# A change to a kernel

A Trainium2 kernel in raw Bass. Each change is traced through the code before it is run; then its result is given, and at the end why.

## The inputs

From the reference program:

~~~python
D_MODEL = 1024
BATCH = 1
SEQ = 512
DEPTH = 1
GRID_W = 64
CTX_LEN = 256
N_MIX_GROUPS = 4
D_GROUP = D_MODEL // N_MIX_GROUPS
D_MIX = N_MIX_GROUPS * D_GROUP
A_HEADS = 4
A_QK = 32
A_V = D_GROUP // A_HEADS
Q_BLOCK = 128
ROPE_BASE = 10000.0
B_HEADS = 4
B_DIM = D_GROUP // B_HEADS
WIN_R = 8
WIN_C = 16
POOL_SIZES = (2, 4, 8, 16)
POOL_CH = D_GROUP // len(POOL_SIZES)
HY_CH = D_GROUP
HY_ORDER = 2
HY_SHORT = 3
HY_BANDS = 16
HY_EMB = 1 + 2 * HY_BANDS
HY_HIDDEN = 64
HY_SIN_FREQ = 1.0
HY_MIN_DECAY = math.log(1e-2) / 1.5
HY_MAX_DECAY = math.log(1e-2) / 0.3
D_IN = 2 * A_HEADS * 2 * A_QK + A_HEADS * A_V + 3 * B_HEADS * B_DIM + D_GROUP + (HY_ORDER + 1) * HY_CH
N_EXPERTS = 16
N_EXPERT_GROUPS = 4
TOPK_GROUPS = 1
TOP_K = 2
D_EXPERT = 512
EPS = 1e-6
F32 = jnp.float32
DEPTH_2 = 2
N_META = 16
BLOCK = 128
META_PAD = BLOCK - N_META
RMS_EPS = 1e-6
NEG_INF = -1e30
LRU_WIDTH = D_MODEL // 2
LRU_HEADS = 8
LRU_BLOCK_W = LRU_WIDTH // LRU_HEADS
CONV_W = 4
LRU_C = 8.0
def setup_inputs(seed=0):
    out = dict(first_inputs(seed))
    for name, value in second_inputs(seed + 1).items():
        if name != "x":
            out[name + "_2"] = value
    return out
def setup_inputs(seed=0):
    import zlib
    import numpy as np
    out = dict(_drawn_inputs(seed))
    spreads = {}
    factors = {'a_lambda': 8.0,
     'b_rpb': 8.0,
     'mix_norm_ab_2': 3.708,
     'lru_b_a_2': 44.077,
     'lru_b_i_2': 32.54,
     'q_norm_2': 8.0,
     'k_norm_2': 8.0,
     'attn_sinks_2': 200.0,
     'mix_norm_ret_2': 75.863,
     'lru_conv_b_2': 4.927,
     'ffn_norm_2': 8.0}
    for name, (base, spread) in spreads.items():
        noise = np.random.default_rng([zlib.crc32(name.encode()), seed]).standard_normal(out[name].shape)
        drawn = base * np.exp(spread * noise) if base else spread * noise
        out[name] = jnp.asarray(drawn.astype(out[name].dtype))
    for name, factor in factors.items():
        out[name] = (out[name] * factor).astype(out[name].dtype)
    return out
~~~

## The kernel

This version passes the check below. Parts that the changes do not touch are left out, as marked.

~~~python
import math
from contextlib import ExitStack
import concourse.bass as bass
from concourse import mybir
ALU = mybir.AluOpType
ACT = mybir.ActivationFunctionType
AX_X = mybir.AxisListType.X
F32 = mybir.dt.float32
U32 = mybir.dt.uint32
I32 = mybir.dt.int32
P = 128
D = 1024
KT = D // P
S = 512
C = 256
META = 16
T2 = META + S
HALF2 = T2 // 2
NKEY = C + S
ST = S // P
NKT = NKEY // P
GRID = 64
WIN_R, WIN_C = 8, 16
HEADS = 4
DH = 64
# ... lines 26 to 30 left out
LAM_INIT = 0.8 - 0.6 * math.exp(0.0)
# ... lines 32 to 37 left out
RING = 12
TILE = 1024
# ... lines 40 to 54 left out
START, N_TILES = {}, 0
for _name, _n in STREAM:
    START[_name] = N_TILES
# ... lines 58 to 70 left out
    at, out = 0, {}
# ... lines 72 to 76 left out
    def __init__(self, banks, order, after, released, order_step=0, free_step=0):
        self.bank, self.banks, self.order, self.after, self.released = banks[0], banks, order, after, released
# ... lines 79 to 81 left out
        self.order = 0
        self.releases = [0] * 8
        self.last = [None] * 8
        self.turn = 0
    def take(self, *banks):
        after = sorted({self.last[b] for b in banks if self.last[b] is not None})
        first = banks[0]
        self.releases[first] += 1
        p = Product(banks, self.order, after, self.releases[first])
        for b in banks:
            self.last[b] = (first, self.releases[first])
        self.order += 1
        return p
    def many(self, n, banks=tuple(range(8))):
        out = []
        for _ in range(n):
# ... lines 98 to 105 left out
        for bank in set(pattern):
# ... lines 107 to 109 left out
    def settle(self):
        waits = sorted({x for x in self.last if x is not None})
        self.last = [(b, self.releases[b]) if self.releases[b] else None for b in range(8)]
        self.turn = 0
        return waits
# ... lines 115 to 123 left out
        self.turn = 0
# ... lines 125 to 135 left out
def plan():
# ... lines 137 to 147 left out
        r["hy_f", o] = b.many(4)
        r["hy_i", o] = b.many(2)
# ... lines 150 to 171 stand in the diff
    r["rank"], = b.many(1)
    r["slots"], = b.many(1)
    r["before_jobs"] = b.settle()
# ... lines 175 to 191 left out
    for n, halves in ((0, 2), (1, 1)):
# ... lines 193 to 197 left out
        if n == 0:
# ... lines 199 to 204 left out
            heads = [[b.take(seven_banks(j)[i]) for j in range(2)] for i in (P1, P2)]
            tails = [[b.take(x) for x in seven_banks(j)[P6:]] for j in range(2)]
# ... lines 207 to 213 stand in the diff
    if t == 0:
        return [(0, 0, META)]
# ... lines 216 to 220 left out
def swa_chunks(t):
# ... lines 222 to 224 left out
    if t >= 2:
        chunks += [(META + P, P, t)]
# ... lines 227 to 238 stand in the diff
    c_off, c_n = offsets(CONST)
    f_off, f_n = offsets(FILTER)
    with ExitStack() as ctx:
        def sb(name, *shape):
            return ctx.enter_context(nc.sbuf_tensor(name, [P, *shape], F32))
        def sem(name):
            return ctx.enter_context(nc.semaphore(name))
        ring = sb("ring", RING, TILE)
        x = sb("residual", KT, T2)
        h_flat = sb("normed", KT * NKEY)
        mix = sb("mixed", KT, T2)
# ... lines 250 to 252 left out
        tiny = sb("tiny", 640)
        arena = sb("arena", 23552)
        ps = ctx.enter_context(nc.psum_tensor("products", [P, 8, 512], F32))
        h1 = h_flat[:, :].rearrange("p (k t) -> p k t", k=KT)
        h2 = h_flat[:, 0:KT * T2].rearrange("p (k t) -> p k t", k=KT)
        def par(name):
            o, n = s_off[name]
            return small[:, o:o + n]
# ... lines 261 to 263 left out
        def piece(of, at, *shape):
            n = math.prod(shape)
            v = of[:, at:at + n]
            if len(shape) == 2:
                v = v.rearrange("p (a b) -> p a b", a=shape[0])
            if len(shape) == 3:
                v = v.rearrange("p (a b c) -> p a b c", a=shape[0], b=shape[1])
            if len(shape) == 4:
                v = v.rearrange("p (a b c e) -> p a b c e", a=shape[0], b=shape[1], c=shape[2])
            return v
        ident, ones, head_ones = con("ident"), con("ones"), con("head_ones")
        eps = tiny[:, 0:1]
        silu_c = piece(tiny, 2, KT, 2)
        mod1 = piece(tiny, 18, 16, 2)
        gain1 = piece(tiny, 50, KT, 2)
        mod2 = tiny[:, 66:98]
# ... lines 280 to 282 left out
        neg_lam = tiny[:, 180:181]
        sub_g = tiny[:, 181:182]
        neg_max = piece(tiny, 182, 2, 4)
        row_sum = piece(tiny, 190, 2, 4)
        row_inv = piece(tiny, 198, 2, 4)
# ... lines 288 to 292 left out
        sink_e = piece(tiny, 264, 2, 4)
        lane = tiny[:, 288:416]
        result_no = tiny[:, 416:424]
# ... lines 296 to 301 stand in the diff
        acc1 = piece(arena, 4096, 2, 2, TILE)
        sq_c = piece(arena, 15352, KT, C)
# ... lines 304 to 321 left out
        bias = piece(arena, 17656, HEADS, 15, GRID)
        rope_a = piece(arena, 21496, 2, S)
        pool_inv = piece(arena, 22520, 2, S)
        pool_w = piece(arena, 17400, 2, P)
        aq = piece(arena, 0, 2, S)
        ak = piece(arena, 1024, 2, NKEY)
# ... lines 328 to 340 stand in the diff
        sq_a = piece(arena, 0, KT, T2)
        rows = piece(arena, 0, ST, D)
# ... lines 343 to 348 left out
        both = piece(arena, 0, ST, D)
# ... lines 350 to 404 left out
        out_t = [piece(arena, 8192 + 2048 * i, 8, S // 2) for i in range(3)]
        out_sums = [piece(arena, 14880, 4, TILE), piece(mix_flat, 0, 4, TILE)]
# ... lines 407 to 412 stand in the diff
        act_step = sem("act_step")
# ... lines 414 to 419 left out
        silu_ready = sem("silu_c_ready")
        squares = sem("squares_ready")
        squares_summed = sem("squares_summed")
        rstd_ready = sem("rstd_ready")
        scaled = sem("h_scaled")
        h_ready = sem("h_ready")
# ... lines 426 to 434 stand in the diff
        rows_stored, places, gather_set, result_set = (sem(n) for n in (
            "token_rows_stored", "places_ready", "gather_indices_set", "result_indices_set"))
        e_landed = [sem(f"expert_tile_in_{i}") for i in range(RING)]
# ... lines 438 to 440 left out
        silu_out, hid_ready = sem("silu_ready"), sem("hidden_ready")
# ... lines 442 to 458 left out
        def bank(p, n=512):
            return ps[:, p.bank, 0:n]
        def wide(p, n):
            return ps[:, p.bank:p.bank + len(p.banks), :].rearrange("p b n -> p (b n)")[:, 0:n]
        def plus(value, step, it):
            return value + it * step if it is not None and step else value
        def ready(eng, p, it=None):
            eng.wait_ge(done, plus(p.order + 1, p.order_step, it))
        def read(eng, p, it=None):
            eng.wait_ge(bank_free[p.bank], plus(p.released, p.free_step, it))
        def read_last(eng, p, turns):
            eng.wait_ge(bank_free[p.bank], p.released + p.free_step * (turns - 1))
        def bcast(ap, axis, n):
            a = ap.unsqueeze(axis)
            shape = list(a.shape)
            shape[axis] = n
            return a.to_broadcast(shape)
# ... lines 476 to 481 left out
        class Steps:
            def __init__(self, eng, step):
                self.eng, self.step, self.n, self.it, self.per = eng, step, 0, None, 0
            def link(self, ins):
                ins.then_inc(self.step, 1)
                self.n += 1
                self.eng.wait_ge(self.step, plus(self.n, self.per, self.it))
# ... lines 489 to 495 left out
        def _(sp):
            mod1_end = START["mod1"] + 16
# ... lines 498 to 512 stand in the diff
                turns = (last - first) // RING
                if turns:
# ... lines 515 to 522 stand in the diff
            before = START["ab"]
            for n in range(RING):
                if n == 3:
                    sp.wait_ge(filter_rest_in, 16)
# ... lines 527 to 531 left out
            for t in range(ST):
                read(sp, r["rows"][2 * t])
                read(sp, r["rows"][2 * t + 1])
                sp.dma_start(token_rows[t * P:(t + 1) * P, :], rows[:, t, :]).then_inc(rows_stored, 16)
            sp.wait_ge(jobs_ready, 1)
# ... lines 537 to 553 left out
            for n in range(before, before + RING):
                sp.dma_start(ring[:, n % RING, :], d["weights"][n]).then_inc(landed[n % RING], 16)
# ... lines 556 to 558 left out
        def _(pool):
# ... lines 560 to 566 left out
            for to, name in ((bias, "bias"), (rope_a, "rope_a"), (pool_inv, "pool_inv"), (pool_w, "pool_w")):
# ... lines 568 to 573 stand in the diff
                pool.wait_ge(passed, before)
# ... lines 575 to 614 left out
        def _(pe):
            made = [0]
            tile_no = [0]
            def fill(p, it=None):
                for b, v in p.after:
                    pe.wait_ge(bank_free[b], plus(v, p.free_step, it))
            def finish(p, ins):
                assert p.order == made[0], (p.order, made[0])
                made[0] += 1
                ins.then_inc(done, 1)
# ... lines 625 to 630 left out
            def begin(ins):
                ins.then_inc(begun, 1)
# ... lines 633 to 776 left out
            def token_major(p, acts, w, n_tok, last, it=None):
                fill(p, it)
                for k in range(KT):
                    m = pe.matmul(ps[0:n_tok, p.bank, :], acts(k), w[k // 2][:, k % 2, :], start=(k == 0), stop=(k == KT - 1))
                    if last and k % 2 == 0:
# ... lines 782 to 846 stand in the diff
                summed_square(sq_a, [r["ms_2"]], [(0, S)], 1)
# ... lines 848 to 887 left out
                def turn():
                    for k in range(KT):
                        m = pe.transpose(ps[:, 2 + k // 4, (k % 4) * P:(k % 4 + 1) * P], job_in[:, k * P:(k + 1) * P], ident)
                        if k % 4 == 3:
                            m.then_inc(e_done, 1)
# ... lines 893 to 969 left out
                def scores(i):
                    t, a = GROUPS[i]
                    q0, nq = swa_queries(t)
                    p = r["swa_s", i]
                    fill(p)
                    for hh in range(4):
                        j, kv = 2 * a + hh // 2, hh % 2
                        o = DH * kv
                        for col, key, n in swa_keys(t):
                            m = pe.matmul(ps[0:nq, hh, col:col + n], qk[o:o + DH, j, q0:q0 + nq], qk[o:o + DH, 4, key:key + n],
                                          start=True, stop=True)
                    finish(p, m)
# ... lines 982 to 1200 left out
        def _(act):
# ... lines 1202 to 1207 left out
            def root(p_list, pieces, out):
                for p, (at, n) in zip(p_list, pieces):
                    ready(act, p)
                    act.activation(out[:, at:at + n], bank(p, n), ACT.Ln, bias=eps).then_inc(bank_free[p.bank], 1)
                for p, (at, n) in zip(p_list, pieces):
                    read(act, p)
                    act.activation(out[:, at:at + n], out[:, at:at + n], ACT.Exp, scale=-0.5).then_inc(rstd_ready, 1)
            def copy(p, out, src, scale=1.0, it=None):
                ready(act, p, it)
                act.activation(out, src, ACT.Copy, scale=scale).then_inc(bank_free[p.bank], 1)
# ... lines 1218 to 1261 left out
            def projections():
                scale = 32 ** -0.5
# ... lines 1264 to 1276 left out
                for t in range(NKT):
                    copy(r["v"][t], vals[:, t], bank(r["v"][t]).rearrange("p (a c) -> p a c", a=2))
# ... lines 1279 to 1301 stand in the diff
                act.wait_ge(mod2_ready, 1)
                for k in range(KT):
                    act.wait_ge(scaled, 2 * KT + k + 1)
                    act.activation(h2[:, k, 0:S], h2[:, k, 0:S], ACT.Identity, bias=mod2[:, 8 + k:9 + k]).then_inc(h_ready, 1)
                read(act, r["router"])
                act.activation(rt[1], rt[0], ACT.Exp).then_inc(route_exp, 1)
                for i, p in enumerate(r["rows"]):
                    copy(p, rows[:, i // 2, (i % 2) * 512:(i % 2 + 1) * 512], bank(p))
            def experts():
                act.wait_ge(jobs_ready, 1)
                n_jobs = act.value_load(n_jobs_i[0:1, 0:1], min_val=MIN_JOBS, max_val=MAX_JOBS)
                def turned(at, it):
                    for h in range(2):
                        act.wait_ge(e_done, plus(at + h, 5, it))
                        act.activation(job_t[:, 4 * h:4 * h + 4], ps[:, 2 + h, :].rearrange("p (k t) -> p k t", k=4), ACT.Copy)\
                           .then_inc(job_turned, 1)
# ... lines 1318 to 1470 left out
        def _(dve):
# ... lines 1472 to 1474 left out
            ts = dve.tensor_scalar
            stt = dve.scalar_tensor_tensor
            def add_square(sq, k, base, w):
                dve.wait_ge(squares, base + k + 1)
                if k > 0:
                    ins = tt_(sq[:, 0, 0:w], sq[:, 0, 0:w], sq[:, k, 0:w], ALU.add)
                    if k == KT - 1:
                        ins.then_inc(squares_summed, 1)
                    else:
                        link(ins)
            def norm(gain, src, dst, n, rs, sem_, root):
                dve.wait_ge(rstd_ready, ROOTS[root])
                for k in range(KT):
                    stt(dst[:, k, 0:n], src[:, k, 0:n], gain[:, k:k + 1], rs, ALU.mult, ALU.mult).then_inc(sem_, 1)
# ... lines 1489 to 1501 stand in the diff
                            if last_v:
                                dve.wait_ge(mod_read, i)
                            else:
                                dve.wait_ge(dve_step, first_sum[0])
                            ins = stt(acc, w, silu_c[:, k, v:v + 1], acc, ALU.mult, ALU.add)
                        if last_v:
                            ins.then_inc(mod_read, 1)
                        else:
# ... lines 1510 to 1515 stand in the diff
                dve.wait_ge(small_in, 16)
                dve.wait_ge(silu_ready, 1)
                for i, p in enumerate((r["f_h1"], r["f_h2"])):
# ... lines 1519 to 1523 left out
                    ts(a, bank(p)[0:64], b[0:64], None, ALU.add).then_inc(bank_free[p.bank], 1)
# ... lines 1525 to 1600 left out
            def projections():
# ... lines 1602 to 1605 left out
                for i in range(4):
                    p = r["rope"][i]
                    to = aq[:, i] if i < 2 else ak[:, i - 2, C:]
# ... lines 1609 to 1613 left out
                    dve.wait_ge(roped, i + 1)
# ... lines 1615 to 1621 left out
                for i in range(2):
                    for g in range(2):
                        w = 2 << (2 * i + g)
                        o = DH * g
                        mean = pool_s[2 * i + g][o:o + DH, i, 8 - w // 2:8 - w // 2 + S]
# ... lines 1627 to 1643 stand in the diff
                al = par("a_lambda").rearrange("p (v c) -> p v c", v=4)
# ... lines 1645 to 1693 stand in the diff
                tt_(mod2, ps[:, p.bank, 0:32], par("ada_b")[:, 16:48], ALU.add).then_inc(bank_free[p.bank], 1)
                read(dve, p)
                stt(gain2, mod2[:, 16:24], 1.0, par("norm2_g"), ALU.add, ALU.mult).then_inc(mod2_ready, 1)
                dve.wait_ge(mod2_ready, 1)
                for i, p in enumerate(r["w_out"]):
                    ready(dve, p)
                    xi = x[:, i, META:T2]
                    stt(xi, bank(p), mod2[:, i:i + 1], xi, ALU.mult, ALU.add).then_inc(bank_free[p.bank], 1)
# ... lines 1702 to 1874 left out
                def maxima(i):
                    t, a = GROUPS[i]
                    nq, (col, _, n) = swa_queries(t)[1], swa_keys(t)[-1]
                    mc, mw = SWA_MASKS.get(t, (0, col + n))
                    p = r["swa_s", i]
                    ready(dve, p)
                    s = ps[0:nq, 0:4, 0:col + n]
                    link(tt_(s, s, bcast(swa_mask[0:nq, mc:mc + mw], 1, 4), ALU.add))
                    nm = neg_max[0:nq, i % 2]
                    link(dve.tensor_reduce(nm, s, AX_X, ALU.max, negate=True))
                    link(tt_(nm, nm, neg_sink[0:nq, 4 * a:4 * a + 4], ALU.min))
                    tt_(sink_d[0:nq, i % 2], nm, neg_sink[0:nq, 4 * a:4 * a + 4], ALU.subtract).then_inc(swa_max, 1)
                def take_o(i):
                    t, a = GROUPS[i]
                    q0, nq = swa_queries(t)
                    p = r["swa_o", i]
                    ready(dve, p)
                    dve.tensor_copy(mix[:, 4 + 2 * a:6 + 2 * a, q0:q0 + nq],
                                    ps[:, p.bank, 0:2 * P].rearrange("p (j q) -> p j q", j=2)[:, :, 0:nq]).then_inc(bank_free[p.bank], 1)
# ... lines 1894 to 2215 left out
    head_ones = np.kron(np.eye(2), np.ones((DH, DH)))
# ... lines 2217 to 2223 left out
    earlier = (i[:, None] < i[None, :]).astype(f)
    out["const"] = np.concatenate([np.eye(P), ones, head_ones, swap_a, swap_q, win, falling, earlier], 1)
    inv = 10000.0 ** (-np.arange(8, dtype=f) / 8)
# ... lines 2227 to 2233 left out
    inv = 500000.0 ** (-np.arange(8, dtype=f) / 8)
    a = t[None, :] * inv[r % 8][:, None]
    on = (r < 16)[:, None]
    out["rope_q"] = np.stack([np.where(on, np.cos(a), 1.0), np.where(on, np.where(r < 8, -1, 1)[:, None] * np.sin(a), 0.0)], 1)
    inv = 10000.0 ** (-np.arange(P, dtype=f) / P)
# ... lines 2239 to 2260 left out
    inv = []
    for w in (2, 4, 8, 16):
        inv.append(1.0 / (np.clip(t + w // 2, 0, S) - np.clip(t - w // 2, 0, S)))
    inv = np.repeat(np.stack(inv), DH, 0).reshape(2, P, S).transpose(1, 0, 2)
    out["pool_inv"] = inv
    return {k: np.ascontiguousarray(v, dtype=np.float32) for k, v in out.items()}
def lay_out(x, c, ctx, c_ctx, norm1_g, norm2_g, ada_w, ada_b, w_in, w_out, a_lambda, a_subln_g, b_rpb,
# ... lines 2268 to 2283 left out
    def tiles(w):
        w = np.asarray(w)
        kk, m = w.shape
        return w.reshape(kk // P, P, m // P, P).transpose(2, 1, 0, 3).reshape(m // P, P, kk)
# ... lines 2288 to 2303 left out
    w_in0, w_out0, ada0 = (np.asarray(w)[0] for w in (w_in, w_out, ada_w))
    ada = ada0.reshape(KT, P, 6, TILE).transpose(2, 0, 1, 3).reshape(6 * KT, P, TILE)
# ... lines 2306 to 2312 left out
    ab = np.asarray(ab_w_in_2)[0]
    q_heads = np.array([4 * kv + j for j in range(4) for kv in range(2)])
    q_cols = (q_heads[:, None] * DH + np.arange(DH)).ravel()
    ab_tiles = np.concatenate([tiles(ab[:, 0:1024]), tiles(ab[:, 1024:1536][:, q_cols]), tiles(ab[:, 1536:1664])])
    ab_v = tiles(ab[:, 1664:1792])
# ... lines 2318 to 2333 left out
    for h in range(RET_HEADS):
        heads += [moving(ret[:, 2048 + h * 512:2560 + h * 512]), tiles(ret[:, h * 256:h * 256 + 256]),
                  tiles(ret[:, 1024 + h * 256:1280 + h * 256]), tiles(ret[:, 4096 + h * 512:4608 + h * 512])]
# ... lines 2337 to 2343 stand in the diff
        assert parts[name].shape == (n, P, TILE), (name, parts[name].shape)
    weights = np.concatenate([parts[name] for name, _ in STREAM], 0)
    small = {
# ... lines 2347 to 2349 left out
        "subln_g": np.tile(np.asarray(a_subln_g).reshape(DH, 1), (2, 1)), "pool_scale": rows(pool_scale),
# ... lines 2351 to 2364 left out
    wide = np.pad(rpb, ((0, 0), (1, 1), (GRID - WIN_C, GRID - WIN_C)))
# ... lines 2366 to 2368 left out
    bias = np.concatenate([picked[:, :, 1:16], picked[:, :, 0:15]], 0)
# ... lines 2370 to 2374 left out
    def feature_major(v):
        v = np.asarray(v)
        return v.reshape(-1, KT, P).transpose(2, 1, 0)
# ... lines 2378 to 2398 left out
~~~

## The check

Each version is built for the chip and then run in the instruction-level simulator with its race detector on. The run must end, and the outputs must be finite and agree with the reference within bounds. A version can fail by a data race, a semaphore race, a deadlock, NaN or inf, wrong values, a read of memory that it has not written, or a refusal by the build. The simulator fills memory that was never written with NaN and refuses most reads of bytes that still belong to an earlier tile.

## Change 1, to the kernel above

~~~diff
--- before.py
+++ after.py
@@ -150,22 +150,29 @@
     for name, n in (("aq", 2), ("ak", 4), ("rope", 4), ("bq", 2), ("bk", 4), ("pool", 2), ("v", NKT),
                     ("pool_w", 2)):
         r[name] = b.many(n)
-    r["mod2"] = b.take(7)
-    b.order -= 1
-    pair = 0
-    for i in range(-1, len(UNITS)):
-        if i + 1 < len(UNITS):
-            r["scores", i + 1] = []
-            for _ in range(2 if UNITS[i + 1][0] == "A" else 1):
-                r["scores", i + 1].append(b.take(2 * pair, 2 * pair + 1))
-                pair = 1 - pair
-        if i >= 0:
-            r["T", i] = [b.take(4), b.take(5)]
-            r["PV", i] = b.take(6)
-    r["mod2"].order = b.order
-    b.order += 1
-    r["subln"] = [b.take(4), b.take(5)]
-    r["before_w_out"] = b.settle()
+    def scores(s, kind):
+        if s < len(STEPS):
+            r["scores", s, kind] = b.take(0, 1, 2) if kind == "A" else b.take(3, 4)
+    def turned(s, kind):
+        r["T", s, kind] = [b.take(5), b.take(6)]
+    def weighed(s, kind):
+        if s >= 0:
+            r["PV", s, kind] = b.take(7)
+    scores(0, "A")
+    scores(0, "B")
+    for s in range(len(STEPS)):
+        scores(s + 1, "A")
+        turned(s, "A")
+        weighed(s - 1, "B")
+        scores(s + 1, "B")
+        turned(s, "B")
+        weighed(s, "A")
+        if s in OUT_AT:
+            r["OT", OUT_AT[s]] = [b.take(5), b.take(6)]
+    weighed(len(STEPS) - 1, "B")
+    r["mod2"] = b.take(0)
+    r["OT", ST - 1] = [b.take(5), b.take(6)]
+    b.turn = 1
     r["w_out"] = b.many(8)
     r["ms_2"], r["router"] = b.many(2)
     r["rows"] = b.many(8)
@@ -207,7 +214,8 @@
             r["ret_out"] = [[heads[0][j], heads[1][j], *tails[j]] for j in range(2)]
             r["ret_out"] += [[b.take(x) for x in seven_banks(j)] for j in range(2)]
     return r
-UNITS = [(a, h, t) for a in "AB" for h in range(HEADS) for t in range(ST)]
+STEPS = [(t, h) for t in range(ST) for h in range(HEADS)]
+OUT_AT = {HEADS * t + 5: t for t in range(ST - 1)}
 GROUPS = [(t, a) for t in range(5) for a in range(2)]
 HALVES2 = [(0, HALF2), (HALF2, HALF2)]
 def swa_keys(t):
@@ -227,12 +235,14 @@
     return chunks
 SWA_MASKS = {0: (2 * META + 3 * P, META), 1: (META + 2 * P, META + P)}
 ROOTS, _made = {}, 0
-for _name, _n in (("ms_x", 1), ("ms_c", 1), ("subln", 2), ("ms_2", 1), ("ms_f", 1), ("ms_ab", 2), ("qk_ms", 10),
+for _name, _n in (("ms_x", 1), ("ms_c", 1), ("ms_2", 1), ("ms_f", 1), ("ms_ab", 2), ("qk_ms", 10),
                   (("ffn_ms", 0), 2), ("ms_ret", 2), (("ffn_ms", 1), 1)):
     _made += _n
     ROOTS[_name] = _made
-MIXED_1 = 4
+MIXED_1 = 2
 MIXED_2 = MIXED_1 + 4
+def mod2_tile(j):
+    return 2 * (j % 2) + j // 16, j // 2 % 8
 def two_blocks(nc, d):
     r = plan()
     s_off, s_n = offsets(SMALL)
@@ -296,6 +306,7 @@
         partition = tiny[:, 424:425]
         pool_turn = tiny[:, 426:427]
         unused_row = tiny[:, 425:426]
+        sub_ms, sub_ln, sub_rs = (tiny[:, a:a + HEADS] for a in (428, 432, 436))
         kc = piece(arena, 0, ST, 2, 256)
         ks = piece(arena, 2048, ST, 2, 256)
         dft = piece(arena, 4096, 2, ST, S)
@@ -328,13 +339,14 @@
         bq = piece(arena, 2560, 2, S)
         bk = piece(arena, 3584, 2, NKEY)
         vals = piece(arena, 5120, NKT, 2, 256)
-        o_a = piece(arena, 8192, 2, S)
-        prob = piece(arena, 9216, 2, 2, NKEY)
+        o_tok = piece(arena, 8192, 2, 2, 256)
+        prob_a = piece(arena, 9216, 2, NKEY)
+        prob_b = arena[:, 10752:10752 + NKEY]
         prob_t = piece(arena, 12288, 2, NKT, P)
         raw_a = piece(arena, 13824, 4, S)
-        prob_sq = piece(arena, 13824, 2, S)
-        sub_rs_t = arena[:, 14848:15872]
+        o_sq = arena[:, 13824:13824 + 256]
         acc2 = piece(h_flat, D, 4, TILE)
+        mod_term = h_flat[:, 5 * D:6 * D]
         pool_u = piece(arena, 9216, 2, S + 16)
         pool_s = [piece(arena, 10272 + 1056 * i, 2, S + 16) for i in range(4)]
         pool_y = piece(arena, 9216 + 1056 * 5, 2, S)
@@ -407,6 +419,7 @@
         landed = [sem(f"weights_in_{i}") for i in range(RING)]
         begun = sem("tile_begun")
         mod_read = sem("modulation_tiles_read")
+        mod_scaled, mod_added = sem("pool_modulation_scaled"), sem("pool_modulation_added")
         done = sem("products_done")
         bank_free = [sem(f"bank_free_{i}") for i in range(8)]
         dve_step = sem("dve_step")
@@ -426,9 +439,9 @@
         mod1_ready, mod2_ready = sem("mod1_ready"), sem("mod2_ready")
         conv_ready, spec_ready, z_ready = sem("conv_ready"), sem("spectrum_ready"), sem("z_ready")
         roped, pooled = sem("roped"), sem("pooled")
-        max_ready, exp_ready, prob_ready = sem("max_ready"), sem("exp_ready"), sem("prob_ready")
+        max_a, max_b, prob_ready, inv_b = sem("max_a"), sem("max_b"), sem("prob_ready"), sem("row_inverse_b")
         bias_set, lam_arg, lam_exp = sem("bias_set"), sem("lam_arg"), sem("lam_exp")
-        sub_sq = sem("o_a_squares")
+        sub_sum, sub_logs, sub_root, sub_done = (sem(n) for n in ("o_a_squares", "o_a_logs", "o_a_roots", "o_a_normed"))
         mixed = sem("mixed_ready")
         route_exp, chosen, jobs_ready = (sem(n) for n in ("router_exp", "experts_chosen", "jobs_ready"))
         passed = sem("waits_passed")
@@ -498,15 +511,16 @@
             mod2, mod2_end = START["mod2"], START["mod2"] + 32
             def read_by(t):
                 if t < mod1_end:
-                    return mod_read, t + 1
+                    return mod_read, t + 1, RING
                 if t < mod2:
-                    return begun, t - mod1_end + 2
+                    return begun, t - mod1_end + 2, RING
                 if t < mod2_end:
-                    return mod_read, 16 + t - mod2 + 1
-                return begun, t - mod1_end - 32 + 3
+                    j = t - mod2
+                    return (mod_added, j // 2 + 1, RING // 2) if j % 2 else (mod_read, 16 + j // 2 + 1, RING // 2)
+                return begun, t - mod1_end - 32 + 3, RING
             def load(n):
                 if n >= RING:
-                    sem_, value = read_by(n - RING)
+                    sem_, value, _ = read_by(n - RING)
                     sp.wait_ge(sem_, value)
                 sp.dma_start(ring[:, n % RING, :], d["weights"][n]).then_inc(landed[n % RING], 16)
             def stream(first, last):
@@ -515,8 +529,8 @@
                     with sp.Fori(0, turns) as it:
                         for s in range(RING):
                             n = first + s
-                            sem_, value = read_by(n - RING)
-                            sp.wait_ge(sem_, it * RING + value)
+                            sem_, value, step = read_by(n - RING)
+                            sp.wait_ge(sem_, it * step + value)
                             sp.dma_start(ring[:, n % RING, :], d["weights"][it * RING + n]).then_inc(landed[n % RING], 16)
                 for n in range(first + turns * RING, last):
                     load(n)
@@ -568,6 +582,20 @@
                 pool.dma_start(to, d[name]).then_inc(att_in, 16)
             ready(pool, r["mod1"])
             pool.dma_start(dft, d["dft_half"]).then_inc(dft_in, 16)
+            pool.wait_ge(silu_ready, 1)
+            ready(pool, r["scores", 0, "A"])
+            for j in range(1, 32, 2):
+                n = START["mod2"] + j
+                part, k = mod2_tile(j)
+                w = ring[:, n % RING, :]
+                pool.wait_ge(landed[n % RING], 16 * (n // RING + 1))
+                if k == 0:
+                    pool.tensor_scalar(acc2[:, part], w, silu_c[:, k, 0:1], None, ALU.mult).then_inc(mod_added, 1)
+                else:
+                    pool.tensor_scalar(mod_term, w, silu_c[:, k, 0:1], None, ALU.mult).then_inc(mod_scaled, 1)
+                    pool.wait_ge(mod_scaled, j // 2 - part + 2)
+                    pool.tensor_tensor(acc2[:, part], acc2[:, part], mod_term, ALU.add).then_inc(mod_added, 1)
+                pool.wait_ge(mod_added, j // 2 + 1)
             pool.wait_ge(jobs_ready, 1)
             n_jobs = pool.value_load(n_jobs_i[0:1, 0:1], min_val=MIN_JOBS, max_val=MAX_JOBS)
             def waited(before):
@@ -782,65 +810,90 @@
                         begin(m)
                 finish(p, m)
             def attentions():
-                def scores(i):
-                    kind, h, t = UNITS[i]
-                    for c, p in enumerate(r["scores", i]):
+                def scores(s, kind):
+                    if s == len(STEPS):
+                        return
+                    t, h = STEPS[s]
+                    p = r["scores", s, kind]
+                    o = 64 * (h % 2)
+                    fill(p)
+                    if kind == "A":
+                        for c, at, key, width in ((0, 0, 0, 512), (1, NKEY, 0, 256), (1, 1024, 256, 512), (0, 512, 512, 256)):
+                            rows_ = slice(o + 32 * c, o + 32 * c + 32)
+                            m = pe.matmul(wide(p, 2 * NKEY)[:, at:at + width], aq[rows_, h // 2, t * P:(t + 1) * P],
+                                          ak[rows_, h // 2, key:key + width], start=True, stop=True)
+                            if s == 0 and at == 0:
+                                begin(m)
+                    else:
+                        for at, width in ((0, 512), (512, 256)):
+                            m = pe.matmul(wide(p, NKEY)[:, at:at + width], bq[o:o + DH, h // 2, t * P:(t + 1) * P],
+                                          bk[o:o + DH, h // 2, at:at + width], start=True, stop=True)
+                    finish(p, m)
+                def turn(s, kind):
+                    of = prob_a[:, 0] if kind == "A" else prob_b
+                    if kind == "A":
+                        pe.wait_ge(prob_ready, s + 1)
+                    else:
+                        read(pe, r["scores", s, "B"])
+                    for j, p in enumerate(r["T", s, kind]):
                         fill(p)
-                        if kind == "A":
-                            o, n, q, k = 64 * (h % 2) + 32 * c, 32, aq, ak
-                            if i == 0 and c == 0:
-                                pe.wait_ge(roped, 4)
-                                read(pe, r["ak"][3])
-                                read(pe, r["ak"][1])
-                        else:
-                            o, n, q, k = 64 * (h % 2), 64, bq, bk
-                        for at, width in ((0, 512), (512, 256)):
-                            m = pe.matmul(wide(p, NKEY)[:, at:at + width], q[o:o + n, h // 2, t * P:(t + 1) * P],
-                                          k[o:o + n, h // 2, at:at + width], start=True, stop=True)
-                            if i == 0 and c == 0 and at == 0:
-                                begin(m)
+                        for kt in range(4 * j, min(4 * j + 4, NKT)):
+                            m = pe.transpose(ps[:, p.bank, (kt % 4) * P:(kt % 4 + 1) * P], of[:, kt * P:(kt + 1) * P], ident)
                         finish(p, m)
+                def weigh(s, kind):
+                    t, h = STEPS[s]
+                    a = "AB".index(kind)
+                    p = r["PV", s, kind]
+                    fill(p)
+                    for kt in range(NKT):
+                        if kt % 4 == 0:
+                            read(pe, r["T", s, kind][kt // 4])
+                        m = pe.matmul(ps[:, p.bank, 0:DH], prob_t[:, a, kt, :], vals[:, kt, a, h * DH:(h + 1) * DH],
+                                      start=(kt == 0), stop=(kt == NKT - 1))
+                    finish(p, m)
+                def feature_major(t):
+                    pe.wait_ge(sub_done, t + 1)
+                    read(pe, r["PV", HEADS * t + 3, "B"])
+                    for a, p in enumerate(r["OT", t]):
+                        fill(p)
+                        for c in range(2):
+                            m = pe.transpose(ps[:, p.bank, c * P:(c + 1) * P], o_tok[:, t % 2, a, c * P:(c + 1) * P], ident)
+                        finish(p, m)
+                pe.wait_ge(roped, 4)
+                for j in (1, 3):
+                    read(pe, r["ak"][j])
+                scores(0, "A")
                 read(pe, r["bq"][1])
                 for j in range(4):
                     read(pe, r["bk"][j])
+                scores(0, "B")
                 for j in range(NKT):
                     read(pe, r["v"][j])
-                fill(r["mod2"])
-                scores(0)
-                for i, (kind, h, t) in enumerate(UNITS):
-                    if i + 1 < len(UNITS):
-                        scores(i + 1)
-                    pe.wait_ge(prob_ready, i + 1)
-                    for j, p in enumerate(r["T", i]):
-                        fill(p)
-                        for kt in range(4 * j, min(4 * j + 4, NKT)):
-                            m = pe.transpose(ps[:, p.bank, (kt % 4) * P:(kt % 4 + 1) * P], prob[:, i % 2, 0, kt * P:(kt + 1) * P], ident)
-                        finish(p, m)
-                    p = r["PV", i]
-                    fill(p)
-                    o = DH * (h % 2)
-                    for kt in range(NKT):
-                        if kt % 4 == 0:
-                            read(pe, r["T", i][kt // 4])
-                        m = pe.matmul(ps[o:o + DH, p.bank, 0:P], vals[:, kt, 0 if kind == "A" else 1, h * DH:(h + 1) * DH],
-                                      prob_t[:, i % 2, kt, :], start=(kt == 0), stop=(kt == NKT - 1))
-                    finish(p, m)
+                for s in range(len(STEPS)):
+                    scores(s + 1, "A")
+                    turn(s, "A")
+                    if s > 0:
+                        weigh(s - 1, "B")
+                    scores(s + 1, "B")
+                    turn(s, "B")
+                    weigh(s, "A")
+                    if s in OUT_AT:
+                        feature_major(OUT_AT[s])
+                weigh(len(STEPS) - 1, "B")
                 p = r["mod2"]
+                fill(p)
+                pe.wait_ge(mod_read, 16 + 16)
+                pe.wait_ge(mod_added, 16)
                 for i in range(32):
-                    if i % 8 == 0:
-                        pe.wait_ge(mod_read, 16 + i + 8)
                     m = pe.matmul(ps[:, p.bank, i:i + 1], acc2[:, i // 8, (i % 8) * P:(i % 8 + 1) * P], ones[:, 0:1],
                                   start=True, stop=True)
                 finish(p, m)
                 tile_no[0] += 32
-                for c, p in enumerate(r["subln"]):
-                    fill(p)
-                    pe.wait_ge(sub_sq, 1)
-                    finish(p, pe.matmul(bank(p), head_ones, prob_sq[:, c], start=True, stop=True))
+                feature_major(ST - 1)
             def first_out():
-                for b, v in r["before_w_out"]:
-                    pe.wait_ge(bank_free[b], v)
                 pe.wait_ge(mixed, MIXED_1)
+                for p in r["pool_w"] + r["OT", ST - 1]:
+                    read(pe, p)
                 for i in range(8):
                     linear(k8(weights("w_out", i)), mix[:, :, 0:S], [r["w_out"][i]], [(0, S)])
             def router():
@@ -1279,23 +1332,53 @@
             def attentions():
                 act.wait_ge(lam_arg, 1)
                 act.activation(lam_t[:, 66:68], lam_t[:, 64:66], ACT.Exp).then_inc(lam_exp, 1)
-                unit = [0]
-                def exps(i):
-                    for c, p in enumerate(r["scores", i]):
-                        unit[0] += 1
-                        act.wait_ge(max_ready, unit[0])
-                        act.activation(prob[:, i % 2, c], wide(p, NKEY), ACT.Exp, bias=neg_max[:, i % 2, c:c + 1],
-                                       accum_out=row_sum[:, i % 2, c:c + 1]).then_inc(bank_free[p.bank], 1)
-                exps(0)
-                for i in range(len(UNITS)):
-                    for j, p in enumerate(r["T", i]):
+                def exps(s, kind):
+                    if s == len(STEPS):
+                        return
+                    p = r["scores", s, kind]
+                    act.wait_ge(max_a if kind == "A" else max_b, s + 1)
+                    for c in range(2 if kind == "A" else 1):
+                        i = c if kind == "A" else 2
+                        to, of = (prob_a[:, c], wide(p, 2 * NKEY)[:, c * NKEY:(c + 1) * NKEY]) if kind == "A" else (prob_b, wide(p, NKEY))
+                        ins = act.activation(to, of, ACT.Exp, bias=neg_max[:, s % 2, i:i + 1], accum_out=row_sum[:, s % 2, i:i + 1])
+                    ins.then_inc(bank_free[p.bank], 1)
+                def turned(s, kind):
+                    for j, p in enumerate(r["T", s, kind]):
                         n = 4 if j == 0 else 2
-                        copy(p, prob_t[:, i % 2, 4 * j:4 * j + n], bank(p, n * P).rearrange("p (k q) -> p k q", k=n))
-                    if i + 1 < len(UNITS):
-                        exps(i + 1)
-                read(act, r["PV", HEADS * ST - 1])
-                act.activation(prob_sq, o_a, ACT.Square, scale=DH ** -0.5).then_inc(sub_sq, 1)
-                root(r["subln"], [(0, S), (S, S)], sub_rs_t)
+                        copy(p, prob_t[:, "AB".index(kind), 4 * j:4 * j + n], bank(p, n * P).rearrange("p (k q) -> p k q", k=n))
+                def weighed(s, kind):
+                    t, h = STEPS[s]
+                    if kind == "B":
+                        act.wait_ge(inv_b, s + 1)
+                    p = r["PV", s, kind]
+                    copy(p, o_tok[:, t % 2, "AB".index(kind), h * DH:(h + 1) * DH], bank(p, DH),
+                         row_inv[:, s % 2, 0:1] if kind == "A" else row_inv[:, s % 2, 2:3])
+                def roots(t):
+                    act.wait_ge(sub_sum, t + 1)
+                    act.activation(sub_ln, sub_ms, ACT.Ln, bias=eps, scale=1.0 / DH).then_inc(sub_logs, 1)
+                    act.wait_ge(sub_logs, t + 1)
+                    act.activation(sub_rs, sub_ln, ACT.Exp, scale=-0.5).then_inc(sub_root, 1)
+                def feature_major(t):
+                    for a, p in enumerate(r["OT", t]):
+                        copy(p, mix[:, 2 * a:2 * a + 2, t * P:(t + 1) * P], bank(p, 2 * P).rearrange("p (c q) -> p c q", c=2),
+                             sub_g if a == 0 else 1.0)
+                exps(0, "A")
+                exps(0, "B")
+                for s in range(len(STEPS)):
+                    turned(s, "A")
+                    if s > 0:
+                        weighed(s - 1, "B")
+                    exps(s + 1, "A")
+                    turned(s, "B")
+                    exps(s + 1, "B")
+                    weighed(s, "A")
+                    if s % HEADS == 0 and s > 0:
+                        roots(s // HEADS - 1)
+                    if s in OUT_AT:
+                        feature_major(OUT_AT[s])
+                weighed(len(STEPS) - 1, "B")
+                roots(ST - 1)
+                feature_major(ST - 1)
             def router():
                 squares_of(x[:, :, META:T2], sq_a, S, lambda k: read(act, r["w_out"][k]))
                 root([r["ms_2"]], [(0, S)], rstd)
@@ -1489,13 +1572,13 @@
             first_sum = [0]
             def mod_terms(first, last):
                 for i in range(first, last):
-                    n = START["mod1"] + i if i < 16 else START["mod2"] + i - 16
+                    n = START["mod1"] + i
                     w = ring[:, n % RING, :]
                     part, k = i // 8, i % 8
                     dve.wait_ge(landed[n % RING], 16 * (n // RING + 1))
-                    for v in range(2 if i < 16 else 1):
-                        acc = acc1[:, part, v] if i < 16 else acc2[:, part - 2]
-                        last_v = v == 1 or i >= 16
+                    for v in range(2):
+                        acc = acc1[:, part, v]
+                        last_v = v == 1
                         if k == 0:
                             ins = ts(acc, w, silu_c[:, k, v:v + 1], None, ALU.mult)
                         else:
@@ -1510,6 +1593,16 @@
                             ins.then_inc(dve_step, 1)
                             me.n += 1
                             first_sum[0] = me.n
+            def mod2_term(j):
+                n = START["mod2"] + j
+                part, k = mod2_tile(j)
+                w, acc = ring[:, n % RING, :], acc2[:, part]
+                dve.wait_ge(landed[n % RING], 16 * (n // RING + 1))
+                if k == 0:
+                    ts(acc, w, silu_c[:, k, 0:1], None, ALU.mult).then_inc(mod_read, 1)
+                else:
+                    dve.wait_ge(mod_read, 16 + j // 2)
+                    stt(acc, w, silu_c[:, k, 0:1], acc, ALU.mult, ALU.add).then_inc(mod_read, 1)
             def filters():
                 dve.memset(eps, EPS)
                 dve.memset(sin2[64:65], 1.0).then_inc(eps_set, 1)
@@ -1627,17 +1720,12 @@
                         link(tt_(mean, mean, pool_inv[o:o + DH, i], ALU.mult))
                         ins = tt_(pool_y[o:o + DH, i], mean, pool_u[o:o + DH, i, 8:8 + S], ALU.subtract)
                     ins.then_inc(pooled, 1)
-                for i, p in enumerate(r["pool_w"]):
-                    ready(dve, p)
-                    ts(mix[:, 4 + i, 0:S], bank(p), par("pool_scale")[:, i:i + 1], None, ALU.mult).then_inc(bank_free[p.bank], 1)
-            def attentions():
                 link(dve.tensor_tensor_scan(lane, ones, ones, -1.0, ALU.mult, ALU.add))
                 link(dve.tensor_reduce(partition, con("earlier"), AX_X, ALU.add))
                 link(ts(partition, partition, -1.0, float(P - 1), ALU.mult, ALU.add))
                 link(ts(unused_row, partition, float(2 * S + 1), None, ALU.add))
                 link(ts(result_no, lane[:, 0:2 * ST], float(P), 1.0, ALU.mult, ALU.add))
                 link(ts(result_no, result_no, partition, None, ALU.add))
-                ready(dve, r["v"][-1])
                 for h in range(HEADS):
                     ins = tt_(bias[:, h], bias[:, h], bcast(con("win_mask"), 1, 15), ALU.add)
                 link(ins)
@@ -1645,49 +1733,58 @@
                 link(tt_(lam_t[:, 0:64].rearrange("p (a c) -> p a c", a=2), al[:, 0:4:2], al[:, 1:4:2], ALU.mult))
                 dve.tensor_reduce(lam_t[:, 64:66], lam_t[:, 0:64].rearrange("p (a c) -> p a c", a=2), AX_X, ALU.add)\
                     .then_inc(lam_arg, 1)
+                link(ts(sub_g, par("subln_g"), 1.0 - LAM_INIT, None, ALU.mult))
+                for i, p in enumerate(r["pool_w"]):
+                    ready(dve, p)
+                    ts(mix[:, 4 + i, 0:S], bank(p), par("pool_scale")[:, i:i + 1], None, ALU.mult).then_inc(bank_free[p.bank], 1)
+            def attentions():
+                def maxima(s, kind):
+                    if s == len(STEPS):
+                        return
+                    t, h = STEPS[s]
+                    p = r["scores", s, kind]
+                    ready(dve, p)
+                    if kind == "A":
+                        dve.tensor_reduce(neg_max[:, s % 2, 0:2], wide(p, 2 * NKEY).rearrange("p (c k) -> p c k", c=2), AX_X, ALU.max,
+                                          negate=True).then_inc(max_a, 1)
+                    else:
+                        sc = wide(p, NKEY)
+                        b = bias[:, h, 7 - 2 * t:15 - 2 * t, :].rearrange("p a b -> p (a b)")
+                        link(tt_(sc[:, C:NKEY], sc[:, C:NKEY], b, ALU.add))
+                        dve.tensor_reduce(neg_max[:, s % 2, 2:3], sc, AX_X, ALU.max, negate=True).then_inc(max_b, 1)
+                def joined(s):
+                    read(dve, r["scores", s, "A"])
+                    sums, inv = row_sum[:, s % 2], row_inv[:, s % 2]
+                    link(dve.reciprocal(inv[:, 0:2], sums[:, 0:2]))
+                    link(stt(inv[:, 1:2], inv[:, 1:2], neg_lam, sums[:, 0:1], ALU.mult, ALU.mult))
+                    stt(prob_a[:, 0], prob_a[:, 1], inv[:, 1:2], prob_a[:, 0], ALU.mult, ALU.add).then_inc(prob_ready, 1)
+                def head_squares(t):
+                    read(dve, r["PV", HEADS * t + 3, "A"])
+                    of = o_tok[:, t % 2, 0]
+                    link(tt_(o_sq, of, of, ALU.mult))
+                    dve.tensor_reduce(sub_ms, o_sq.rearrange("p (h c) -> p h c", h=HEADS), AX_X, ALU.add).then_inc(sub_sum, 1)
+                def head_norm(t):
+                    dve.wait_ge(sub_root, t + 1)
+                    of = o_tok[:, t % 2, 0].rearrange("p (h c) -> p h c", h=HEADS)
+                    tt_(of, of, bcast(sub_rs, 2, DH), ALU.mult).then_inc(sub_done, 1)
+                maxima(0, "A")
                 dve.wait_ge(lam_exp, 1)
                 link(tt_(neg_lam, lam_t[:, 67:68], lam_t[:, 66:67], ALU.subtract))
                 link(ts(neg_lam, neg_lam, -LAM_INIT, None, ALU.add))
-                link(ts(sub_g, par("subln_g"), 1.0 - LAM_INIT, None, ALU.mult))
-                def maxima(i):
-                    kind, h, t = UNITS[i]
-                    for c, p in enumerate(r["scores", i]):
-                        ready(dve, p)
-                        s = wide(p, NKEY)
-                        if kind == "B":
-                            b = bias[:, h, 7 - 2 * t:15 - 2 * t, :].rearrange("p a b -> p (a b)")
-                            link(tt_(s[:, C:NKEY], s[:, C:NKEY], b, ALU.add))
-                        dve.tensor_reduce(neg_max[:, i % 2, c:c + 1], s, AX_X, ALU.max, negate=True).then_inc(max_ready, 1)
-                def take_o(i):
-                    kind, h, t = UNITS[i]
-                    p = r["PV", i]
-                    o = DH * (h % 2)
-                    ready(dve, p)
-                    to = o_a[o:o + DH, h // 2] if kind == "A" else mix[o:o + DH, 2 + h // 2]
-                    dve.tensor_copy(to[:, t * P:(t + 1) * P], ps[o:o + DH, p.bank, 0:P]).then_inc(bank_free[p.bank], 1)
-                maxima(0)
-                for i, (kind, h, t) in enumerate(UNITS):
-                    n = 2 if kind == "A" else 1
-                    for p in r["scores", i]:
-                        read(dve, p)
-                    inv = row_inv[:, i % 2]
-                    link(dve.reciprocal(inv[:, 0:n], row_sum[:, i % 2, 0:n]))
-                    p0, p1 = prob[:, i % 2, 0], prob[:, i % 2, 1]
-                    if kind == "A":
-                        link(tt_(inv[:, 1:2], inv[:, 1:2], neg_lam, ALU.mult))
-                        link(ts(p1, p1, inv[:, 1:2], None, ALU.mult))
-                        stt(p0, p0, inv[:, 0:1], p1, ALU.mult, ALU.add).then_inc(prob_ready, 1)
-                    else:
-                        ts(p0, p0, inv[:, 0:1], None, ALU.mult).then_inc(prob_ready, 1)
-                    if i + 1 < len(UNITS):
-                        maxima(i + 1)
-                    if i >= 1:
-                        take_o(i - 1)
-                    mod_terms(16 + i, 17 + i)
-                take_o(len(UNITS) - 1)
-                dve.wait_ge(rstd_ready, ROOTS["subln"])
-                for c in range(2):
-                    stt(mix[:, c, 0:S], o_a[:, c], sub_g, sub_rs_t[:, c * S:(c + 1) * S], ALU.mult, ALU.mult).then_inc(mixed, 1)
+                maxima(0, "B")
+                for s in range(len(STEPS)):
+                    joined(s)
+                    if s in OUT_AT:
+                        head_norm(OUT_AT[s])
+                    maxima(s + 1, "A")
+                    if s % HEADS == 0 and s > 0:
+                        head_squares(s // HEADS - 1)
+                    mod2_term(2 * s)
+                    read(dve, r["scores", s, "B"])
+                    dve.reciprocal(row_inv[:, s % 2, 2:3], row_sum[:, s % 2, 2:3]).then_inc(inv_b, 1)
+                    maxima(s + 1, "B")
+                head_squares(ST - 1)
+                head_norm(ST - 1)
             def first_out():
                 p = r["mod2"]
                 ready(dve, p)
@@ -2337,7 +2434,7 @@
     ro = np.asarray(ret_w_out_2)[0]
     ro = tiles(ro).reshape(KT, P, 2, TILE).transpose(0, 2, 1, 3).reshape(16, P, TILE)
     parts = {"dft": k["dft"], "mod1": ada[:16], "hyena": hy[[4, 5, 0, 1, 2, 3]], "mixers": mixers, "values": values,
-             "mod2": ada[16:], "w_out": tiles(w_out0), "ab": ab_tiles, "ab_values": ab_v,
+             "mod2": np.stack([ada[16 + 8 * mod2_tile(j)[0] + mod2_tile(j)[1]] for j in range(32)]), "w_out": tiles(w_out0), "ab": ab_tiles, "ab_values": ab_v,
              "lru_gates": gates, "ab_out": ab_o, "ffn0": ffn[0], "ret": np.concatenate(heads), "ret_out": ro,
              "ffn1": ffn[1]}
     for name, n in STREAM:
~~~

### Trace

1. Hunks, in order.
- plan: A scores take banks 0-2, B scores 3-4, T 5-6, PV 7, OT 5-6, `mod2` 0. One `settle` goes.
- `STEPS` (16), `OUT_AT` = {5:0, 9:1, 13:2}.
- `ROOTS` loses `subln`, `MIXED_1` = 2, `mod2_tile` is new.
- `sub_ms/ln/rs` at tiny 428-440.
- arena: `o_tok` 8192-9216, `prob_a` 9216-10752, `prob_b` 10752-11520, `o_sq` 13824-14080; `mod_term` at h_flat 5120-6144.
- New semaphores `mod_scaled`, `mod_added`, `max_a`, `max_b`, `inv_b`, `sub_*`.
- SP: `read_by` returns a step.
- Pool: the odd mod2 tiles.
- PE: new `scores`, `turn`, `weigh`, `feature_major`, `first_out` waits.
- ACT: new `attentions`.
- DVE: `mod_terms` trimmed, `mod2_term` added, setup moved into `projections`, `ready(dve, r["v"][-1])` removed, new loop.
- Host: mod2 tiles permuted.

2. Product order. PE makes scores(0,A), scores(0,B), then per trip scores A, T A, PV(s-1,B), scores B, T B, PV A, OT. After the loop come PV(15,B), mod2, OT(3). The plan takes them in the same sequence, so `assert p.order == made[0]` holds. `begin(m)` fires only at s=0, `at == 0`, kind A: once, as before.

3. mod2 counts. On Pool, `part` = 2 + j//16. At j=3 `mod_scaled` has 1 and the wait is 1-2+2=1. At j=15 both are 7; at j=19, 9-3+2=8 against 8; at j=31, 15-3+2=14 against 14. `mod_added` ends at 16, which PE waits for. On DVE j=2 waits 17, made by j=0, and the total is 32. In SP's loop j+12 keeps parity and j//2 grows by 6 = `RING // 2`. The `stream` ranges are left out. The host applies the same `mod2_tile`. The counts agree.

4. Do `acc2` and `mod_term` overwrite `h1` under a reader? h_flat has 8·768 = 6144 words, so `mod_term` fits. Pool waits `ready(pool, r["scores", 0, "A"])`, and DVE passes the same wait in `maxima(0, "A")` before `mod2_term(0)`. The Trainium skill (TensorE: Matmul & The Clock Gate) states that matmuls end in program order, so the projection reads are over. This also replaces the removed `ready` on `v[-1]`. Pool's operands are all SBUF, and each dependent Pool pair has a wait. The `att_in` wait ahead of the moved `bias` add is left out.

5. Single buffers.
- ACT writes `prob_a` in `exps(s + 1, "A")` after `turned(s, "A")`, whose `ready` covers the transposes and, through `prob_ready`, `joined(s)`.
- `prob_b` follows `turned(s, "B")` in the same way.
- `prob_t[:, 0]` is rewritten after `weighed(s, "A")`, and `prob_t[:, 1]` after `weighed(s - 1, "B")`.
- `prob_a` and `prob_b` lie on `pool_u`/`pool_s`. DVE finishes pooling and passes `ready` on `pool_w` before `max_a` rises.
- `o_sq` ends at 14080, below `pool_y` at 14496.
- `o_tok[:, 0]` is rewritten in trip 8, after OT(0) was copied out in trip 5.
Each rewrite has its wait.

6. Small statistics. `row_inv[:, s % 2, 0:2]` is rewritten in `joined(s)` after `read` of scores(s,A). That Exp follows `weighed(s-2,B)`, whose product waited in `fill` for PV(s-2,A)'s release. `row_sum[.., 2]` is rewritten after ACT waited on `inv_b`. `sub_ms` and `o_sq` are reused only after the `sub_root` wait, and `sub_rs` after `sub_done` → OT → ACT copy. `row_inv[.., 2]` rests on the release by a later ACT instruction; the Trainium skill (PSUM — Partial Sum Buffer) gives ScalarE a strict FIFO queue. No gap here.

7. Cycles? Trip 0: PE scores(1,A) needs exps(0,A), which needs `max_a` 1 from before the loop. `turn(0,A)` needs `joined(0)`, which needs `lam_exp`, ACT's first instruction. Trip 4: `head_squares(0)` reads PV(3,A), released in ACT trip 3, and `roots(0)` ends ACT trip 4. Trip 5: `head_norm(0)` gets `sub_root` 1; PE's `feature_major(0)` gets `sub_done` 1 and PV(3,B) from ACT trip 4. At the end PV(15,A) → `sub_sum` 4 → `roots(3)` → `sub_done` 4 → OT(3). Every wait points backwards. The two removed `mixed` increments and two removed `rstd_ready` increments match the new constants.

8. Values. `inv1` = (1/s1)·neg_lam·s0, prob = p1·inv1 + p0, and the PV copy scales by 1/s0, giving p0/s0 − λ·p1/s1. PV is [128 queries, 64]. The head mean square uses `scale=1.0 / DH`. OT puts A in `mix` 0-1 with `sub_g` per feature partition and B in `mix` 2-3. Map c=1 covers columns 768-1536 with keys 0-256, then 256-768; no matmul crosses a bank. `start=True` clears bits, not data. `ACT.Copy` now takes a [128,1] pointer as scale, a form an ACTIVATE accepts in general. The arithmetic matches.

9. The A scores in PSUM, s=0 (h=0, o=0), from `((0, 0, 0, 512), (1, NKEY, 0, 256), (1, 1024, 256, 512), (0, 512, 512, 256))`:
- matmul 1: rows 0-31, columns 0-512, bank 0;
- matmul 2: rows 32-63, columns 768-1024, bank 1;
- matmul 3: rows 32-63, bank 2;
- matmul 4: rows 0-31, columns 512-768, bank 1.
For odd h the rows are 64-95 and 96-127, with the same banks. All outputs span 128 partitions. In the old code each `c` had its own bank pair and its own `fill`.

Are matmuls 2 and 4 kept apart? The only wait is `fill(p)` ahead of all four; `begin` sits on matmul 1 and `finish` on matmul 4. The Trainium skill (PSUM — Partial Sum Buffer) says different row tiles may not use one bank at the same time, that software must synchronise them, and that such a pair raises the collision error. Program order does not suffice, since row tiles run concurrently. Matmul 3 shares matmul 2's rows and probably delays matmul 4 in practice. That matmul 2's writes have landed when matmul 4 starts writing, the Trainium skill does not say. No printed line orders the two writes to bank 1.

10. Remaining PSUM. Banks 3-4 pass PE → DVE → ACT by `done`, `max_b`, `bank_free[3]`. Banks 5-7 pass by `fill` and `ready`. `mod2` in bank 0 waits for exps(15,A). `w_out` after `b.turn = 1` inherits `last` for banks 1, 2 and 4 from their group leaders; the body of `many` is left out.

11. Weighing. Counts, buffers, cycles and arithmetic close. The one open item is bank 1, written from two row tiles with no semaphore between them, met already in scores(0,A) and again in every step. If the intervening matmul 3 counts as separation, the version passes. On the printed lines, the forecast is a PSUM bank conflict reported as a data race at the first A scores.

Verdict before the run: it fails with a data race (chance of passing: 40 in 100).

### Result

The version failed with a data race.

~~~text
PsumBankConflict: PSUM bank conflict (core 0): PE WRITE(products) and the earlier PE WRITE(products) both use PSUM bank 1, partitions 0-31, and nothing orders them: the earlier instruction is PE instruction #450 and engine PE is only synchronized with PE instructions through #448. PSUM collision: two Tensor Engine matmuls from different row tiles (stationary operands at SBUF partitions 32 and 0, tiling mode 32x128) write the same PSUM bank quadrant (partitions 0-127 and 0-127) without ordering. The PE array runs different row tiles of one tiling mode concurrently; on trn2 this is NRT error 1004 (PSUM_COLLISION) at 4 or more fp32 columns per matmul and silently wrong sums at 1-2 columns.
Prior Instruction I-1603 :  PE Matmult out=[dt.float32@products_set+768:[[4096, 128], [1, 256]]] in=[dt.float32@arena_set+754688:[[23552, 32], [1, 256]], dt.float32@arena_set+753664:[[23552, 32], [1, 128]]] start_tensor_calc=True stop_tensor_calc=True tile_size=(32, 128) tile_position=(32, 0) 
Current Instruction I-1605 :  PE Matmult out=[dt.float32@products_set+512:[[4096, 128], [1, 256]]] in=[dt.float32@arena_set+1536:[[23552, 32], [1, 256]], dt.float32@arena_set:[[23552, 32], [1, 128]]] start_tensor_calc=True stop_tensor_calc=True tile_size=(32, 128) tile_position=(0, 0)  update:S[products_done]++1
~~~

## Trying a fix

Step 9 found this fault. Prior I-1603, PE #450, is its matmul 2 (tile_position (32, 0), products +768); current I-1605 is its matmul 4 ((0, 0), +512), both in bank 1. PE is synchronized only through #448. Matmul 4 must wait for matmul 2's completion.

~~~diff
--- before.py
+++ after.py
@@ -441,4 +441,5 @@
         roped, pooled = sem("roped"), sem("pooled")
         max_a, max_b, prob_ready, inv_b = sem("max_a"), sem("max_b"), sem("prob_ready"), sem("row_inverse_b")
+        second_map = sem("second_map_in_shared_bank")
         bias_set, lam_arg, lam_exp = sem("bias_set"), sem("lam_arg"), sem("lam_exp")
         sub_sum, sub_logs, sub_root, sub_done = (sem(n) for n in ("o_a_squares", "o_a_logs", "o_a_roots", "o_a_normed"))
@@ -821,6 +822,10 @@
                         for c, at, key, width in ((0, 0, 0, 512), (1, NKEY, 0, 256), (1, 1024, 256, 512), (0, 512, 512, 256)):
                             rows_ = slice(o + 32 * c, o + 32 * c + 32)
+                            if at == 512:
+                                pe.wait_ge(second_map, s + 1)
                             m = pe.matmul(wide(p, 2 * NKEY)[:, at:at + width], aq[rows_, h // 2, t * P:(t + 1) * P],
                                           ak[rows_, h // 2, key:key + width], start=True, stop=True)
+                            if at == NKEY:
+                                m.then_inc(second_map, 1)
                             if s == 0 and at == 0:
                                 begin(m)
~~~

Matmul 2 raises `second_map` once per step on completion, and matmul 4 waits for s + 1, so bank 1 is never written by both row tiles at once. The increment comes earlier in PE order, so no cycle arises, and the next increment follows the wait. `begin` and `finish` stay on other matmuls. The B scores use one row tile per product. The risk is a later fault in left-out lines, such as the moved `bias` setup, that this early stop hid. Chance of passing: 77 in 100.

The patched version passed the check.

The pass confirms that ordering matmul 4 behind matmul 2's completion cures the fault; the patched version was not run on a chip. The three-bank packing stays. Given up is any overlap of those two matmuls, and PE has a wait there in each step. The feared fault in the left-out lines around the `bias` setup did not show in the simulator. The printed window `scores(i)` needs no mending: each `hh` writes its own bank.

## Why change 1 failed

The deciding rule is from the Trainium skill (PSUM — Partial Sum Buffer): matmuls from different row tiles may not write one bank and quadrant at the same time, and software must order them. Before the change each `c` had its own pair, `b.take(2 * pair, 2 * pair + 1)`, so no bank was shared.

The skill page reports the collision error on trn2 at 4 or more columns and these are 256 wide, so a chip is exposed too; whether this pair overlaps there is not run.

The trace in hindsight. Step 9 decided it: it placed both matmuls in bank 1 and found no wait between them. The result settles the doubt of steps 9 and 11: the intervening matmul 3 does not count as ordering for the checker. The patched version adds only `second_map` with its increment and wait, so the other places checked held in the simulator. Steps 3 (`stream` ranges), 4 (`att_in` wait) and 10 (`many`) rested on left-out lines. Step 9's "probably delays matmul 4" was a guess and is not run.

To carry over. When a change packs the outputs of matmuls whose operands cover fewer than 128 rows into fewer PSUM banks, map each matmul to its bank and its operand start partition. For any two from different row tiles of one tiling mode that write one bank and quadrant, the second must be ordered after the first's completion. An increment on the first and a PE wait before the second do this, unless a wait already there, such as `fill` on the bank's release, does.
